# A change to a kernel

A Trainium2 kernel in Tile. Each change is traced through the code before it is run; then its result is given, and at the end why.

## The inputs

From the reference program:

~~~python
D_MODEL = 1024
BATCH = 1
SEQ = 512
DEPTH = 1
GLA_HEADS = 4
GLA_DK = 128
GLA_DV = 256
GLA_GATE_RANK = 16
GLA_TAU = 16.0
GLA_CHUNK = 64
NSA_HEADS = 8
NSA_GROUPS = 2
NSA_REP = NSA_HEADS // NSA_GROUPS
NSA_DH = 64
NSA_CMP_LEN = 32
NSA_CMP_STRIDE = 16
NSA_SLC_LEN = 64
NSA_N_SEL = 16
NSA_WINDOW = 512
NSA_Q_BLOCK = 128
D_FF = 2816
RMS_EPS = 1e-6
NEG = -1e30
GLA_QK_W = GLA_HEADS * GLA_DK
GLA_V_W = GLA_HEADS * GLA_DV
NSA_Q_W = NSA_HEADS * NSA_DH
NSA_KV_W = NSA_GROUPS * NSA_DH
NSA_GATE_W = NSA_HEADS * 3
IN_SPLITS = (GLA_QK_W, GLA_QK_W, GLA_V_W, GLA_V_W, GLA_GATE_RANK,
             NSA_Q_W, NSA_KV_W, NSA_KV_W, NSA_KV_W, NSA_KV_W, NSA_KV_W, NSA_KV_W,
             NSA_GATE_W, D_MODEL, D_MODEL)
IN_WIDTH = 4 * GLA_QK_W // 2 + 2 * GLA_V_W + GLA_GATE_RANK + NSA_Q_W + 6 * NSA_KV_W + NSA_GATE_W + 2 * D_MODEL
CHUNK = 64
MIX_WIDTH = D_MODEL
CONV_A_WIDTH = D_MODEL // 4
CONV_A_K = 3
CONV_B_WIDTH = D_MODEL // 4
CONV_B_K = 31
SB_HEAD_DIM = 64
def setup_inputs(seed=0):
    out = dict(first_inputs(seed))
    for name, value in second_inputs(seed + 1).items():
        if name != "x":
            out[name + "_2"] = value
    return out
def setup_inputs(seed=0):
    import zlib
    import numpy as np
    out = dict(_drawn_inputs(seed))
    spreads = {}
    factors = {'nsa_cmp_pe_k': 8.0,
     'g_attn_2': 4.689,
     'b_conv_b_2': 64.0,
     'ln_b_g_2': 64.0,
     'ln_b_b_2': 64.0,
     'g_ffn_2': 24.55,
     'g_final_2': 8.075}
    for name, (base, spread) in spreads.items():
        noise = np.random.default_rng([zlib.crc32(name.encode()), seed]).standard_normal(out[name].shape)
        drawn = base * np.exp(spread * noise) if base else spread * noise
        out[name] = jnp.asarray(drawn.astype(out[name].dtype))
    for name, factor in factors.items():
        out[name] = (out[name] * factor).astype(out[name].dtype)
    return out
~~~

## The kernel

This version passes the check below. Parts that the changes do not touch are left out, as marked.

~~~python
from contextlib import ExitStack
import concourse.bass as bass
import concourse.tile as tile
from concourse import mybir
from concourse._compat import with_exitstack
F32 = mybir.dt.float32
F32R = mybir.dt.float32r
BF16 = mybir.dt.bfloat16
I32 = mybir.dt.int32
AF = mybir.ActivationFunctionType
OP = mybir.AluOpType
AX = mybir.AxisListType
# ... lines 13 to 18 stand in the diff
    tc: tile.TileContext,
    x: bass.AP,
    norm_mix_pre: bass.AP,
# ... lines 22 to 24 left out
    w_in: bass.AP,
# ... lines 26 to 53 left out
):
    nc = tc.nc
    V, A, P = nc.vector, nc.scalar, nc.gpsimd
    mm = nc.tensor.matmul
# ... lines 58 to 60 left out
    w_in, gla_w_alpha2 = w_in[0], gla_w_alpha2[0]
    w_proj_gla, w_proj_nsa, w_out = w_proj_gla[0], w_proj_nsa[0], w_out[0]
    w_ffn_gate, w_ffn_up, w_ffn_down = w_ffn_gate[0], w_ffn_up[0], w_ffn_down[0]
    w_in_2, w_out_2, w_ff1_2, w_ff2_2 = w_in_2[0], w_out_2[0], w_ff1_2[0], w_ff2_2[0]
    H0, H1 = slice(0, 512), slice(512, 1024)
# ... lines 66 to 71 stand in the diff
    def load_x(t):
        xt = base.tile([128, 1024], F32, name="xt", tag=f"x{t}")
        nc.sync.dma_start(xt, x[t * 128:(t + 1) * 128, :])
        return xt
    def gain(src):
        g = base.tile([128, 1024], F32, name="gain", tag="gain", bufs=2)
# ... lines 78 to 97 stand in the diff
        hi = base.tile(shape, F32R, name="whi", tag="whi", bufs=4)
        lo = base.tile(shape, F32R, name="wlo", tag="wlo", bufs=4)
        A.copy(hi, st)
        lo_eng[0].tensor_tensor(out=lo, in0=st, in1=hi.bitcast(F32), op=OP.subtract)
        return hi, lo
    lo_eng = [V]
    def stage(shape):
        return base.tile(shape, F32, name="wst", tag="wst", bufs=4)
    def load(w, k0, kt, c0, n, step=1):
        st = stage([128, kt, n])
        if step == 1:
            nc.sync.dma_start(st, w[k0 * 128:(k0 + kt) * 128, c0:c0 + n].rearrange("(k p) c -> p k c", p=128))
        else:
            for i in range(kt):
                k = k0 + i * step
                nc.sync.dma_start(st[:, i], w[k * 128:(k + 1) * 128, c0:c0 + n])
        return split_w(st, [128, kt, n])
    def load_cols(w, c0, kt=8, n=128):
        return load(w, 0, kt, c0, n)
    def split_psum(hi, lo, src, scale=None):
        if scale is None:
            A.copy(hi, src)
            V.tensor_tensor(lo, src, hi.bitcast(F32), OP.subtract)
        else:
            A.activation(hi, src, AF.Copy, scale=scale)
            V.scalar_tensor_tensor(lo, src, scale, hi.bitcast(F32), OP.mult, OP.subtract)
    def proj_T(acc, w, hT, cols=slice(0, 128), ts=slice(0, 512)):
        wh, wl = w
        xh, xl = hT
        nk = wh.shape[1]
        for k in range(nk):
# ... lines 129 to 134 stand in the diff
            accs.append(ps(tag))
            ws.append(load_cols(w, c0))
            proj_T(accs[i], ws[i], hT, ts=slice(0, 256))
            if i in (0, 2):
                flush()
        for acc, w in zip(accs, ws):
            proj_T(acc, w, hT, ts=slice(256, 512))
        return accs
    def nat_mm(aT, acc, t, chunks, mid=lambda: None):
        s = slice(t * 128, (t + 1) * 128)
        seq = [(k, j, w) for ks, w in chunks for j, k in enumerate(ks)]
        for i, (k, j, (wh, wl)) in enumerate(seq):
            ah, al = aT(k)
            mm(acc, ah[:, s], wh[:, j, :], start=i == 0, stop=False)
            mm(acc, ah[:, s], wl[:, j, :], start=False, stop=False)
# ... lines 150 to 155 stand in the diff
    def nat_half(aT, w, ks, fin, half, c0=0):
        chunks = []
        for i in range(0, len(ks), 2):
            kk = ks[i:i + 2]
            chunks.append((kk, load(w, kk[0], len(kk), c0 + half * 512, 512, step=max(kk[-1] - kk[0], 1))))
        for t in range(4):
            acc = ps("mm", "nat")
            nat_mm(aT, acc, t, chunks, lambda: flush(2))
            fin(t, half, acc)
    def small(name, n=1, bufs=12):
        return base.tile([128, n], F32, name=name, tag=f"small{n}", bufs=bufs)
# ... lines 167 to 171 left out
        st[half] = sq
# ... lines 173 to 182 left out
    def new_hT():
        return (base.tile([128, 8, 512], F32R, name="hTh", tag="hTh"),
                base.tile([128, 8, 512], F32R, name="hTl", tag="hTl"))
    def norm_T(t, g, hT):
        xn = base.tile([128, 1024], F32, name="xn", tag="xn", bufs=2)
        st = {}
        for h in range(2):
            half_sq(X[t][:, HALF[h]], h, st)
        r = rstd2(st)
        for h in range(2):
            V.scalar_tensor_tensor(xn[:, HALF[h]], X[t][:, HALF[h]], r, g[:, HALF[h]], OP.mult, OP.mult)
        def to_hT():
            for h in range(2):
                tp = ps("pt", "tp").rearrange("p (k t) -> p k t", k=4)
                for k in range(4):
                    nc.tensor.transpose(tp[:, k, :], xn[:, (h * 4 + k) * 128:(h * 4 + k + 1) * 128], ident)
                s = (slice(None), slice(h * 4, h * 4 + 4), slice(t * 128, (t + 1) * 128))
                split_psum(hT[0][s], hT[1][s], tp)
        pending.append(to_hT)
    pending = []
    def flush(least=1):
        if len(pending) >= least:
            pending.pop(0)()
    def table(name):
        tc.keep_in_program_order(A.preload_act_table_set(name))
    OFF = dict(gq=0, gk=512, gv=1024, gr=2048, ga=3072, nq=3088, kc=3600, vc=3728, ks=3856,
               vs=3984, kw=4112, vw=4240, gate=4368, mg=4392, mn=5416)
# ... lines 210 to 218 stand in the diff
        def mk(name, dt=F32, shape=(128, 512), tag=None, bufs=1):
            return b.tile(list(shape), dt, name=name, tag=tag or name, bufs=bufs)
        return p, mk
    def close(p):
        p.__exit__(None, None, None)
    p1, to = pool("p1")
    VS = to("VS", F32R, (128, 4, 2, 2, 2, 64))
    VF = to("VF", shape=(128, 4, 64))
# ... lines 227 to 229 left out
    oN = to("oN", shape=(128, 4, 512))
    KC = to("KC", F32R, (128, 2, 2, 32))
    VCB = [to(f"vcb{g}", F32R, (128, 4, 2, 64)) for g in range(2)]
    P.memset(causal, 1)
# ... lines 234 to 247 stand in the diff
        V.tensor_copy(misc[:, t, :], acc[:, 256:NM])
# ... lines 249 to 254 stand in the diff
    nc.sync.dma_start(wa[0:16], gla_w_alpha2)
    nc.sync.dma_start(wa[16:17], gla_b_alpha)
    rst = tg("rst")
# ... lines 258 to 262 left out
    gng = to("gng", shape=(128, 2))
    nc.sync.dma_start(gng, gla_norm_g.rearrange("o (a p) -> p (o a)", p=128))
    vG = [base.tile([128, 1024], F32, name="vG", tag="gain" if t < 2 else "xn", bufs=2) for t in range(4)]
# ... lines 266 to 273 left out
    V.tensor_scalar(gates, gates, 1.0, 0.5, op0=OP.add, op1=OP.mult)
# ... lines 275 to 277 left out
    for hd in range(4):
# ... lines 279 to 283 left out
        A.activation(e, e, AF.Exp, scale=-1.0)
        A.activation(e, e, AF.Ln, bias=1.0)
        V.scalar_tensor_tensor(l, zp, 0.0, e, OP.min, OP.subtract)
        la.append(l)
    natural(hT_k, w_in, list(range(8)), fin_v, c0=OFF["gv"])
# ... lines 289 to 291 left out
        for k0 in (0, 4):
# ... lines 293 to 311 left out
        A.activation(eb, b, AF.Exp, scale=1.0 / 16)
        A.activation(enb, b, AF.Exp, scale=-1.0 / 16)
        V.tensor_tensor(ed.rearrange("p (c t) -> p c t", t=64), b3[:, :, 63:64].to_broadcast([128, 8, 64]), b3,
                        OP.subtract)
        A.activation(ed, ed, AF.Exp, scale=1.0 / 16)
# ... lines 317 to 348 left out
                o = ps("pt", "og")
# ... lines 350 to 368 left out
    for nm, s1, spe in (("k", nsa_cmp_w1_k, nsa_cmp_pe_k), ("v", nsa_cmp_w1_v, nsa_cmp_pe_v)):
# ... lines 370 to 373 left out
        pt = ps("pt", "pept")
# ... lines 375 to 386 left out
    def compress_in(nm):
        acc = ps()
        proj_T(acc, load_cols(w_in, OFF["kc" if nm == "k" else "vc"]), hT)
        Xc = to("Xc" + nm, shape=(128, 16, 2, 32), tag="SGp2" if nm == "k" else "SGp3")
        P.memset(Xc[:, :, :, 31:32], 0.0)
        for g in range(2):
            for a in range(2):
                src = acc[g * 64:(g + 1) * 64, :]
                src = bass.AP(tensor=src.tensor, offset=src.offset + a,
# ... lines 396 to 401 stand in the diff
               start=l == 0, stop=l == 15)
        th = tg("th", shape=(64, 64), bufs=2)
# ... lines 404 to 417 stand in the diff
            pv = ps("s", "pv")
            mm(pv[:, 0:64], hr.rearrange("p a n -> p (a n)"), w2v, start=True, stop=True)
# ... lines 420 to 432 stand in the diff
    P.iota(negd, pattern=[[1, 512]], base=-384, channel_multiplier=-1, allow_small_or_imprecise_dtypes=True)
    P.affine_select(out=negd, in_=negd, compare_op=OP.is_ge, fill=-BIG, base=384,
                    pattern=[[-1, 512]], channel_multiplier=1)
    PCT = [(tn(f"PCh{g}", F32R), tn(f"PCl{g}", F32R)) for g in range(2)]
    KH = {(br, g): tn(f"KH{br}{g}", F32R) for br in "sw" for g in range(2)}
    KL = {(br, g): tn(f"KL{br}{g}", F32R) for br in "sw" for g in range(2)}
    QSp = [base.tile([128, 2, 512], F32R, name="QSp", tag=f"x{i}") for i in range(4)]
    QS = [QSp[h // 2][:, h % 2] for h in range(8)]
    for i in range(4):
        acc = ps()
        proj_T(acc, load_cols(w_in, OFF["nq"] + i * 128), hT)
        for u in range(2):
            s, o = slice(u * 64, u * 64 + 64), slice(64 - u * 64, 128 - u * 64)
# ... lines 446 to 454 stand in the diff
            for u in range(2):
# ... lines 456 to 461 stand in the diff
    P.iota(negc, pattern=[[-128, 4], [16, 32]], base=31, channel_multiplier=-1,
           allow_small_or_imprecise_dtypes=True)
    P.affine_select(out=negc, in_=negc, compare_op=OP.is_ge, fill=-BIG, base=-31,
# ... lines 465 to 469 left out
    P.affine_select(out=valid, in_=valid, compare_op=OP.is_ge, fill=0.0, base=-31,
                    pattern=[[0, 1]], channel_multiplier=1)
    pct = [ps("pt", f"pct{g}") for g in range(2)]
    for j in range(4):
        sc = ps("s", "sc")
        s3 = sc.rearrange("p (h a n) -> p h a n", h=8, a=2)
# ... lines 476 to 481 stand in the diff
        V.tensor_tensor(tcx, tcx, s3[:, :, 0], OP.add)
        V.tensor_reduce(st[:, 0], tcx, axis=AX.X, op=OP.max)
        V.tensor_tensor(tcx, tcx, st[:, 0, :, None].to_broadcast([128, 8, 32]), OP.subtract)
        A.activation(tcx, tcx, AF.Exp)
        V.tensor_reduce(st[:, 1], tcx, axis=AX.X, op=OP.add)
        V.reciprocal(st[:, 2], st[:, 1])
        V.tensor_tensor(st[:, 2], st[:, 2], gview[:, j, :, 0], OP.mult)
        if j == 0:
            V.tensor_scalar(st[:, 2], st[:, 2], valid, None, op0=OP.mult)
        V.tensor_tensor(tcx, tcx, st[:, 2, :, None].to_broadcast([128, 8, 32]), OP.mult)
        for g in range(2):
            nc.tensor.transpose(pct[g][:, j * 128:(j + 1) * 128],
                                tcx[:, 4 * g:4 * g + 4, :].rearrange("p h n -> p (h n)"), ident)
    for g in range(2):
# ... lines 496 to 508 stand in the diff
            n = 128 * (j + 1)
            w = max(n, 256)
            sp = ps("s", "sp")
            q = QS[h][:, j * 128:(j + 1) * 128]
# ... lines 513 to 527 stand in the diff
            for j in range(b, 4):
                nc.tensor.transpose(pt[:, (j - b) * 128:(j - b + 1) * 128],
                                    tt[j][:, b * 128:(b + 1) * 128], ident)
            if b < 3:
# ... lines 532 to 578 stand in the diff
    ON = (t4("ONh", F32R, (128, 4, 512)), t4("ONl", F32R, (128, 4, 512)))
# ... lines 580 to 585 stand in the diff
            m = 2 * c + u
# ... lines 587 to 600 stand in the diff
        proj_T(acc, load_cols(w_proj_gla, m * 128), OG)
        V.scalar_tensor_tensor(SG[m], SG[m], 1.0, acc, OP.add, OP.mult)
        V.scalar_tensor_tensor(SG[m], SG[m], 0.5, SN[m], OP.mult, OP.add)
        mh, ml = t4(f"MXh{m}", F32R), t4(f"MXl{m}", F32R)
        A.activation(mh, SG[m], AF.Copy, scale=0.5)
        V.scalar_tensor_tensor(ml, SG[m], 0.5, mh.bitcast(F32), OP.mult, OP.subtract)
# ... lines 607 to 618 left out
    X = [load_x(t) for t in range(4)]
    hT = new_hT()
    g_ffn1 = gain(norm_ffn_pre)
    stat = [{} for _ in range(4)]
    def fin_mix(t, half, acc):
        post_norm_T(t, half, acc, [FX[t][:, 0], FX[t][:, 1]], g_post, g_ffn1, hT, stat[t], V)
# ... lines 625 to 630 stand in the diff
    V.tensor_copy(identb, ident)
    smask = tc3("smask", BF16, (128, 128))
    P.memset(smask, 0.0)
    P.affine_select(out=smask, in_=smask, compare_op=OP.is_gt, fill=-SBIG, base=0,
# ... lines 635 to 637 left out
    def conv_weights():
        for src, dst, k in ((w_conv_a_2, cwa, 3), (w_conv_b_2, cwb, 31)):
            cn = t2("cn", shape=(k, 256))
            nc.sync.dma_start(cn, src[0])
            for a in range(2):
                pt = ps("pt", "cwt")
# ... lines 644 to 646 left out
    for i, src in enumerate((b_conv_b_2, ln_b_g_2, ln_b_b_2)):
# ... lines 648 to 653 left out
    for gi, js in enumerate(groups):
# ... lines 655 to 657 left out
        for j in js:
            if gi == 0 and j < 2:
                ag, au = acc[2 * j], acc[2 * j + 1]
            else:
                ag, au = ps(), ps()
# ... lines 663 to 669 left out
            ah, al = t2("ah", F32R, bufs=10), t2("al", F32R, bufs=10)
            A.copy(ah, sg)
            V.tensor_tensor(al, sg, ah.bitcast(F32), OP.subtract)
            act[j] = (ah, al)
        last = gi == len(groups) - 1
        if last:
            hT = new_hT()
            g_next = gain(g_attn_2)
        def fin_ffn(t, half, acc, gi=gi, last=last):
            f = FA[t][:, HALF[half]]
            if gi == 0:
                A.copy(f, acc)
            else:
                V.tensor_tensor(f, f, acc, OP.add)
            if last:
                post_norm_T(t, half, f, [FA[t][:, H0], FA[t][:, H1]], g_post, g_next, hT, stat[t],
# ... lines 686 to 721 stand in the diff
            mm(z[:, 0:n], QF[i][r, j * 128:(j + 1) * 128], KF[i][r, 0:n], start=True, stop=False)
            mm(z[:, n - 128:n], identb, smask, start=False, stop=True)
            e = t3("sbe", bufs=3)
            L = t3("sbL", bufs=2)
            p = t3(f"sbP{j}", shape=(128, n), bufs=2)
            A.activation(e[:, 0:n], z[:, 0:n], AF.Abs)
            A.activation(e[:, 0:n], e[:, 0:n], AF.Exp, scale=-1.0)
            A.activation(e[:, 0:n], e[:, 0:n], AF.Ln, bias=1.0)
            V.scalar_tensor_tensor(L[:, 0:n], z[:, 0:n], 0.0, e[:, 0:n], OP.min, OP.subtract)
            V.tensor_tensor_scan(e[:, 0:n - 1][:, ::-1], z[:, 1:n][:, ::-1], L[:, 0:n - 1][:, ::-1], SBIG,
# ... lines 732 to 763 stand in the diff
        V.tensor_tensor(YL[k], src, YH[k].bitcast(F32), OP.subtract)
    cb = [t3(f"cb{a}") for a in range(2)]
    G = [t3(f"G{a}", shape=(128, 544)) for a in range(2)]
    def log_sigmoid(dst, src, e):
        A.activation(e, src, AF.Abs)
        A.activation(e, e, AF.Exp, scale=-1.0)
        A.activation(e, e, AF.Ln, bias=1.0)
        V.scalar_tensor_tensor(dst, src, 0.0, e, OP.min, OP.subtract)
    def sigmoid(src):
        th = t3("gth")
# ... lines 774 to 781 stand in the diff
    def conv_b(a, k):
        src = G[a][:, 2 + k:514 + k]
        if k == 0:
# ... lines 785 to 791 stand in the diff
            for a in range(2):
                nc.tensor.transpose(pt[:, a * 128:(a + 1) * 128], cb[a][:, t * 128:(t + 1) * 128], ident)
            st = t3("lst", bufs=2, shape=(128, 6))
            mv = t3("lmv", bufs=2, shape=(128, 2))
# ... lines 796 to 803 stand in the diff
                nc.tensor.transpose(yn[:, t * 128:(t + 1) * 128], ln[t][:, a * 128:(a + 1) * 128], ident)
            y = t3("lny", tag="gac")
            A.activation(y, yn, AF.Identity, scale=cvec[:, 1, a:a + 1], bias=cvec[:, 2, a:a + 1])
# ... lines 807 to 817 stand in the diff
        A.copy(c, pc)
        V.tensor_tensor(m[:, 32:544], c, ph, OP.mult)
        V.tensor_scalar(c, m[:, 30:542], cwa[:, a, 0:1], None, op0=OP.mult)
        V.scalar_tensor_tensor(c, m[:, 31:543], cwa[:, a, 1:2], c, OP.mult, OP.add)
        V.scalar_tensor_tensor(c, m[:, 32:544], cwa[:, a, 2:3], c, OP.mult, OP.add)
        V.tensor_tensor(c, c, pb, OP.mult)
        split_y(a, c)
    def fin_add(t, half, acc):
        V.tensor_tensor(X[t][:, HALF[half]], X[t][:, HALF[half]], acc, OP.add)
    taps = [(a, k) for a in range(2) for k in range(31)]
    def conv_taps(n):
        for _ in range(min(n, len(taps))):
            conv_b(*taps.pop(0))
    def yT(k):
        return YH[k], YL[k]
    accs = first_tiles([(w_in_2, 1280, "mm"), (w_in_2, 1792, "mm"), (w_in_2, 1024, "mm"), (w_in_2, 768, "s")])
# ... lines 834 to 862 stand in the diff
        fin_add(t, half, acc)
        if half:
            norm_T(t, g_next, hT)
# ... lines 866 to 871 stand in the diff
    xg = {}
    for gi in range(4):
        act = {}
        js = list(range(gi * 8, gi * 8 + 8))
        if gi == 0:
            first = first_tiles([(w_ff1_2, j * 128, "mm" if j < 3 else "s") for j in range(4)])
        for j in js:
# ... lines 879 to 886 left out
            ah, al = t4("ah", F32R, bufs=10), t4("al", F32R, bufs=10)
# ... lines 888 to 890 left out
        def fin_ff2(t, half, acc, gi=gi):
# ... lines 892 to 914 left out
def kernel(**inputs):
# ... lines 916 to 922 left out
    for name in _INS:
        a = _np.ascontiguousarray(inputs[name])
        arrays[f"in_{name}_dram"] = a
        args.append(nc.dram_tensor(f"in_{name}_dram", a.shape, _mybir.dt.from_np(a.dtype), kind="ExternalInput").ap())
    for i, (shape, dtype) in enumerate(_OUTS):
        dt = _mybir.dt.from_np(_np.dtype(dtype))
        args.append(nc.dram_tensor(f"out_{i}_dram", shape, dt, kind="ExternalOutput").ap())
# ... lines 930 to 934 left out
~~~

## The check

Each version is built for the chip and then run in the instruction-level simulator with its race detector on. The run must end, and the outputs must be finite and agree with the reference within bounds. A version can fail by a data race, a semaphore race, a deadlock, NaN or inf, wrong values, a read of memory that it has not written, or a refusal by the build. The simulator fills memory that was never written with NaN and refuses most reads of bytes that still belong to an earlier tile. Tile gives a tile its slot at its first write; tiles of one tag take their slots in the order in which the code first writes them, while other ready work may be reordered; a deadlock over slots is found when the kernel is built.

## Change 1, to the kernel above

~~~diff
--- before.py
+++ after.py
@@ -13,6 +13,7 @@
 PSUM = bass.MemoryType.PSUM
 BIG = 1.0e30
 SBIG = 2.0 ** 100
+DBG = {}
 @with_exitstack
 def kernel_body(
     ctx: ExitStack,
@@ -66,6 +67,9 @@
     HALF = (H0, H1)
     base = ctx.enter_context(tc.tile_pool(name="base", bufs=1))
     psum = ctx.enter_context(tc.tile_pool(name="psum", bufs=1, space=PSUM))
+    def tap(name, ap):
+        if name in DBG:
+            nc.sync.dma_start(DBG[name], ap)
     BANKS = dict(mm=3, s=2, pt=2, o=1)
     def ps(tag="mm", name="ps"):
         return psum.tile([128, 512], F32, name=name, tag=tag, bufs=BANKS[tag])
@@ -78,20 +82,17 @@
         nc.sync.dma_start(g, src.to_broadcast([128, 1024]))
         return g
     X = [load_x(0)]
-    grow = base.tile([1, 1024], F32, name="grow", tag="xn", bufs=2)
-    nc.sync.dma_start(grow, norm_mix_pre)
-    X += [load_x(t) for t in range(1, 4)]
-    row1 = base.tile([1, 128], F32, name="row1")
-    V.memset(row1, 1.0)
-    g_pre = base.tile([128, 1024], F32, name="gain", tag="gain", bufs=2)
-    for h in range(2):
-        gp = ps("pt", "gp")
-        mm(gp, row1, grow[:, HALF[h]], start=True, stop=True)
-        V.tensor_copy(g_pre[:, HALF[h]], gp)
+    g_pre = gain(norm_mix_pre)
+    X.append(load_x(1))
     ident = base.tile([128, 128], F32, name="ident")
     P.memset(ident, 0.0)
     P.affine_select(out=ident, in_=ident, compare_op=OP.not_equal, fill=1.0, base=0,
                     pattern=[[-1, 128]], channel_multiplier=1)
+    zero = base.tile([128, 512], BF16, name="zero", tag="wst", bufs=4)
+    V.memset(zero, 0.0)
+    warm = ps("s", "warm")
+    for _ in range(16):
+        mm(warm, zero[:, 0:128], zero, start=True, stop=True)
     nhalf = base.tile([128, 4], F32, name="nhalf")
     P.memset(nhalf, -0.5)
     def split_w(st, shape):
@@ -129,6 +130,15 @@
             mm(acc[:, ts], wh[:, k, cols], xh[:, k, ts], start=k == 0, stop=False)
             mm(acc[:, ts], wh[:, k, cols], xl[:, k, ts], start=False, stop=False)
             mm(acc[:, ts], wl[:, k, cols], xh[:, k, ts], start=False, stop=k == nk - 1)
+    def steps(gen, n=1):
+        for _ in range(n):
+            next(gen, None)
+    def k_steps(acc, w, hT):
+        for k in range(8):
+            mm(acc, w[0][:, k], hT[0][:, k], start=k == 0, stop=False)
+            mm(acc, w[0][:, k], hT[1][:, k], start=False, stop=False)
+            mm(acc, w[1][:, k], hT[0][:, k], start=False, stop=k == 7)
+            yield
     def first_tiles(tiles):
         accs, ws = [], []
         for i, (w, c0, tag) in enumerate(tiles):
@@ -150,6 +160,22 @@
             mm(acc, al[:, s], wh[:, j, :], start=False, stop=i == len(seq) - 1)
             if i == 1:
                 mid()
+    def nat_steps(aT, acc, t, chunks):
+        s = slice(t * 128, (t + 1) * 128)
+        seq = [(k, j, w) for ks, w in chunks for j, k in enumerate(ks)]
+        for i, (k, j, (wh, wl)) in enumerate(seq):
+            ah, al = aT(k)
+            mm(acc, ah[:, s], wh[:, j, :], start=i == 0, stop=False)
+            mm(acc, ah[:, s], wl[:, j, :], start=False, stop=False)
+            mm(acc, al[:, s], wh[:, j, :], start=False, stop=i == len(seq) - 1)
+            yield
+    def half_steps(aT, w, ks, fin, half):
+        chunks = [(ks[i:i + 2], load(w, ks[i], 2, half * 512, 512, step=ks[i + 1] - ks[i]))
+                  for i in range(0, len(ks), 2)]
+        for t in range(4):
+            acc = ps("mm", "nat")
+            yield from nat_steps(aT, acc, t, chunks)
+            fin(t, half, acc)
     def natural(aT, w, ks, fin, c0=0):
         for half in range(2):
             nat_half(aT, w, ks, fin, half, c0)
@@ -210,9 +236,6 @@
     hT = new_hT()
     def hT_k(k):
         return hT[0][:, k], hT[1][:, k]
-    for t in range(4):
-        norm_T(t, g_pre, hT)
-        flush()
     def pool(name):
         p = tc.tile_pool(name=name, bufs=1)
         b = p.__enter__()
@@ -234,14 +257,16 @@
     P.affine_select(out=causal, in_=causal, compare_op=OP.is_ge, fill=0, base=0,
                     pattern=[[1, 128]], channel_multiplier=-1)
     NM = 296
+    ks = ((0, 3), (3, 3), (6, 2))
     wm = []
-    for k0, kt in ((0, 3), (3, 3), (6, 2)):
+    for k0, kt in ks:
         st = stage([128, kt, NM])
+        rows = w_in[k0 * 128:(k0 + kt) * 128].rearrange("(k p) c -> p k c", p=128)
         for c0, n, src in ((0, 128, OFF["vs"]), (128, 128, OFF["vw"]), (256, 16, OFF["ga"]), (272, 24, OFF["gate"])):
-            nc.sync.dma_start(st[:, :, c0:c0 + n], w_in[k0 * 128:(k0 + kt) * 128, src:src + n]
-                              .rearrange("(k p) c -> p k c", p=128))
-        wm.append((list(range(k0, k0 + kt)), split_w(st, [128, kt, NM])))
-    for t in range(4):
+            nc.sync.dma_start(st[:, :, c0:c0 + n], rows[:, :, src:src + n])
+        wm.append(st)
+    X += [load_x(t) for t in (2, 3)]
+    def products(t):
         acc = ps("mm" if t < 3 else "s")
         nat_mm(hT_k, acc[:, 0:NM], t, wm)
         src = acc[:, 0:256].rearrange("p (b g d) -> p b g d", b=2, g=2)
@@ -249,6 +274,19 @@
         split_psum(VS[:, t, :, :, 0, :], VS[:, t, :, :, 1, :], src)
         if t == 3:
             A.copy(VF.rearrange("p a d -> p (a d)"), acc[:, 0:256])
+    norm_T(0, g_pre, hT)
+    flush()
+    wm = [(list(range(k0, k0 + kt)), split_w(st, [128, kt, NM])) for (k0, kt), st in zip(ks, wm)]
+    norm_T(1, g_pre, hT)
+    flush()
+    norm_T(2, g_pre, hT)
+    products(0)
+    norm_T(3, g_pre, hT)
+    flush()
+    products(1)
+    flush()
+    products(2)
+    products(3)
     pg, tg = pool("p1g")
     wa = tg("wa", shape=(17, 512), tag="kns")
     alrT = tg("alrT", shape=(17, 512), tag="gb")
@@ -396,6 +434,7 @@
                               ap=[list(src.ap[0]), [2, 16], [16, 31]])
                 V.tensor_tensor(Xc[a * 64:(a + 1) * 64, :, g, 0:31], src,
                                 pe[nm][a * 64:(a + 1) * 64, :, None].to_broadcast([64, 16, 31]), OP.add)
+        yield
         hp = ps("s", "hp")
         for l in range(16):
             mm(hp[0:64, 0:64], w1[nm][:, l, :], Xc[:, l].rearrange("p g n -> p (g n)"),
@@ -404,14 +443,17 @@
         A.activation(th, hp[0:64, 0:64], AF.Tanh, scale=0.5)
         V.scalar_tensor_tensor(th, th, 1.0, hp[0:64, 0:64], OP.add, OP.mult)
         V.tensor_scalar(th, th, 0.5, None, op0=OP.mult)
-        return th
+        compressed[nm] = th
+    compressed = {}
     def compress_k():
-        hid_k = compress_in("k")
+        yield from compress_in("k")
+        hid_k = compressed["k"]
         pk = ps("s", "pk")
         mm(pk[:, 0:64], w2k.rearrange("e a d -> e (a d)"), hid_k, start=True, stop=True)
         split_psum(KC[:, :, 0, :], KC[:, :, 1, :], pk[:, 0:64].rearrange("p (g n) -> p g n", g=2))
     def compress_v():
-        hid_v = compress_in("v")
+        yield from compress_in("v")
+        hid_v = compressed["v"]
         for g in range(2):
             hr = tg("hr", shape=(64, 4, 32), bufs=2)
             V.tensor_copy(hr, hid_v[:, None, g * 32:(g + 1) * 32].to_broadcast([64, 4, 32]))
@@ -420,13 +462,15 @@
             for a in range(4):
                 split_psum(VCB[g][:, a, 0, :], VCB[g][:, a, 1, :], pv[:, 0:64], scale=blk[:, a:a + 1])
     rGs = {}
+    comp = iter(())
     for hd in range(4):
         rGs[hd] = r_proj(hd)
+        for _ in comp:
+            pass
         gla_head(hd)
-        if hd == 1:
-            compress_k()
-        if hd == 2:
-            compress_v()
+        comp = compress_k() if hd == 1 else compress_v() if hd == 2 else iter(())
+        next(comp, None)
+    tap("oG", vG[1])
     close(pg)
     pn, tn = pool("p1n")
     negd = tn("negd")
@@ -446,9 +490,13 @@
             q = QS[2 * i + u]
             A.activation(q[s], acc[s], AF.Copy, scale=0.125)
             V.scalar_tensor_tensor(q[o], acc[s], 0.125, q[s].bitcast(F32), OP.mult, OP.subtract)
-    for br, nm in (("s", "ks"), ("w", "kw")):
+    def nsa_keys(br, nm):
         acc = ps()
-        proj_T(acc, load_cols(w_in, OFF[nm]), hT)
+        w = load_cols(w_in, OFF[nm])
+        for k in range(8):
+            for i, (a, b) in enumerate(((0, 0), (0, 1), (1, 0))):
+                mm(acc, w[a][:, k], hT[b][:, k], start=k + i == 0, stop=k == 7 and i == 2)
+                yield
         for g in range(2):
             s = slice(g * 64, g * 64 + 64)
             kh, kl = KH[br, g], KL[br, g]
@@ -456,6 +504,8 @@
                 A.copy(kh[u * 64:u * 64 + 64], acc[s])
             for u in range(2):
                 V.tensor_tensor(kl[u * 64:u * 64 + 64], acc[s], kh[s].bitcast(F32), OP.subtract)
+    steps(nsa_keys("s", "ks"), 25)
+    window_keys = nsa_keys("w", "kw")
     pb, tb = pool("p1b")
     biasc = tb("biasc", shape=(128, 4, 8, 32))
     negc = tb("negc", shape=(128, 4, 32))
@@ -476,6 +526,7 @@
         for h in range(8):
             mm(s3[:, h], QS[h][:, j * 128:(j + 1) * 128], KC[:, h // 4].rearrange("p a n -> p (a n)"),
                start=True, stop=True)
+            steps(window_keys)
         tcx = tb("tcx", shape=(128, 8, 32), bufs=4)
         st = tb("cst", shape=(128, 3, 8), bufs=4)
         V.tensor_tensor(tcx, s3[:, :, 1], biasc[:, j], OP.add)
@@ -496,13 +547,15 @@
         split_psum(PCT[g][0], PCT[g][1], pct[g])
     close(pb)
     SGp = [to("SGp", shape=(128, 2, 512), tag=f"SGp{i}") for i in range(4)]
-    SG = [SGp[m // 2][:, m % 2] for m in range(8)]
     pS, tS = pool("p1s")
     def pv_evac(o, dst, tmp):
         A.copy(tmp, o[64:128])
         V.tensor_tensor(dst, o[0:64], tmp, OP.add)
-    def nsa_branch(h, bi, br, bias, o):
-        g = h // 4
+    def nsa_scores(h, bi):
+        g, br = h // 4, "sw"[bi]
+        if bi == 0:
+            bias[0] = tS("bias")
+            A.activation(bias[0], negd, AF.Copy, scale=2.0 ** -(h + 1))
         st = tS("nst", shape=(128, 4, 4), bufs=4)
         tt = []
         for j in range(4):
@@ -513,15 +566,36 @@
             mm(sp[:, 0:w], q, KH[br, g][:, 0:w], start=True, stop=False)
             mm(sp[:, 0:w], q, KL[br, g][:, 0:w], start=False, stop=True)
             p = tS(f"P{j}", shape=(128, n), bufs=3)
-            V.tensor_tensor_reduce(out=p, in0=sp[:, 0:n], in1=bias[:, 384 - 128 * j:512], scale=1.0,
+            V.tensor_tensor_reduce(out=p, in0=sp[:, 0:n], in1=bias[0][:, 384 - 128 * j:512], scale=1.0,
                                    scalar=-3.0e38, op0=OP.add, op1=OP.max, accum_out=st[:, 0, j:j + 1])
             V.tensor_scalar(st[:, 1, j:j + 1], st[:, 0, j:j + 1], -1.0, None, op0=OP.mult)
             A.activation(p, p, AF.Exp, bias=st[:, 1, j:j + 1], accum_out=st[:, 2, j:j + 1])
             tt.append(p)
+            yield
         V.reciprocal(st[:, 3], st[:, 2])
         V.tensor_tensor(st[:, 3], st[:, 3], gview[:, :, h, 1 + bi], OP.mult)
-        for j in range(4):
+        for j in (3, 2, 1, 0):
             V.tensor_scalar(tt[j], tt[j], st[:, 3, j:j + 1], None, op0=OP.mult)
+        weights[h, bi] = tt
+        yield
+    def nsa_values(h, bi):
+        g = h // 4
+        tt = weights.pop((h, bi))
+        parts = []
+        def products():
+            b, rhs = parts.pop(0)
+            if b == 3:
+                if bi == 0:
+                    o[0] = ps("o", "o")
+                    lhs = VCB[g][:, h % 4].rearrange("p a d -> p (a d)")
+                    mm(o[0], lhs, PCT[g][0], start=True, stop=False)
+                    mm(o[0], lhs, PCT[g][1], start=False, stop=False)
+                mm(o[0][0:64, b * 128:512], VF[:, 2 * bi + g, :], rhs[0], start=False, stop=False)
+                return
+            lhs = VS[:, b, bi, g].rearrange("p a d -> p (a d)")
+            for i in range(2):
+                mm(o[0][:, b * 128:512], lhs, rhs[i][:, 0:512 - 128 * b], start=False,
+                   stop=bi == 1 and b == 0 and i == 1)
         for b in (3, 2, 1, 0):
             n = 512 - 128 * b
             pt = ps("pt", "pt")
@@ -532,47 +606,54 @@
                 ph = tS("PTh", F32R, bufs=2)
                 pl = tS("PTl", F32R, bufs=2)
                 split_psum(ph[:, 0:n], pl[:, 0:n], pt[:, 0:n])
-                lhs = VS[:, b, bi, g].rearrange("p a d -> p (a d)")
-                mm(o[:, b * 128:512], lhs, ph[:, 0:n], start=False, stop=False)
-                mm(o[:, b * 128:512], lhs, pl[:, 0:n], start=False, stop=bi == 1 and b == 0)
+                parts.append((b, (ph, pl)))
             else:
                 pf = tS("PTf", shape=(128, 128), bufs=2)
                 A.copy(pf, pt[:, 0:n])
-                mm(o[0:64, b * 128:512], VF[:, 2 * bi + g, :], pf, start=False, stop=False)
-    def nsa_head(h):
-        g = h // 4
-        bias = tS("bias")
-        A.activation(bias, negd, AF.Copy, scale=2.0 ** -(h + 1))
-        o = ps("o", "o")
-        lhs = VCB[g][:, h % 4].rearrange("p a d -> p (a d)")
-        mm(o, lhs, PCT[g][0], start=True, stop=False)
-        mm(o, lhs, PCT[g][1], start=False, stop=False)
-        for bi, br in enumerate("sw"):
-            nsa_branch(h, bi, br, bias, o)
-        i, u = h // 2, h % 2
-        pv_evac(o, oN[u * 64:u * 64 + 64, i], tS("pvt", shape=(64, 512)))
-    def merge_gate(nm, m, dst):
-        acc = ps()
-        proj_T(acc, load_cols(w_in, OFF[nm] + m * 128), hT)
-        A.activation(dst, acc, AF.Tanh, scale=0.5)
-    SN = []
-    def fill_gate(nm):
-        if nm == "mg":
-            m = next(mg)
-            merge_gate(nm, m, SG[m])
-            return
-        m = len(SN)
-        pair = SNp[-1] if m % 2 else base.tile([128, 2, 512], F32, name="SNp", tag=f"x{m // 2}")
-        SNp.append(pair)
-        SN.append(pair[:, m % 2])
-        merge_gate(nm, m, SN[m])
-    SNp, mg = [], iter(range(8))
-    for h, fill in enumerate(("mg mg", "mg mg", "mg mn", "mg mn", "mg mn", "mg mn", "mn", "mn")):
-        nsa_head(h)
-        for nm in fill.split():
-            fill_gate(nm)
-    fill_gate("mn")
-    fill_gate("mn")
+                parts.append((b, (pf,)))
+            yield
+            if b < 3:
+                products()
+            yield
+        products()
+        if bi:
+            i, u = h // 2, h % 2
+            pv_evac(o[0], oN[u * 64:u * 64 + 64, i], tS("pvt", shape=(64, 512)))
+        yield
+    bias, o, weights = [None], [None], {}
+    def merge_gates():
+        for nm in MERGE.split():
+            m = len(SG) if nm == "mg" else len(SN)
+            if nm == "mg":
+                dst = SGp[m // 2][:, m % 2]
+            else:
+                if m % 2 == 0:
+                    SNp.append(base.tile([128, 2, 512], F32, name="SNp", tag=f"x{m // 2}"))
+                dst = SNp[-1][:, m % 2]
+            (SG if nm == "mg" else SN).append(dst)
+            acc = ps()
+            w = load_cols(w_in, OFF[nm] + m * 128)
+            yield from k_steps(acc, w, hT)
+            A.activation(dst, acc, AF.Tanh, scale=0.5)
+    SG, SN, SNp = [], [], []
+    MERGE = "mg mg mg mn mn mg mg mn mn mg mg mn mn mg mn mn"
+    gates_left = merge_gates()
+    units = [(h, bi) for h in range(8) for bi in range(2)]
+    steps(nsa_scores(0, 0), 5)
+    for i, u in enumerate(units):
+        scores = nsa_scores(*units[i + 1]) if i < 15 else iter(())
+        values = nsa_values(*u)
+        for j in range(4):
+            steps(values)
+            steps(gates_left)
+            if j or i < 6:
+                steps(gates_left)
+            steps(scores)
+            steps(values)
+        steps(values)
+        steps(scores)
+    tap("oN", oN[:, 1])
+    steps(gates_left, 999)
     close(pS)
     close(pn)
     p4, t4 = pool("p1m")
@@ -580,6 +661,7 @@
     for i in range(4):
         A.copy(ON[0][:, i], oN[:, i])
         V.tensor_tensor(ON[1][:, i], oN[:, i], ON[0][:, i].bitcast(F32), OP.subtract)
+    OG = new_hT()
     for c in range(4):
         w = load_cols(w_proj_nsa, c * 256, kt=4, n=256)
         for u in range(2):
@@ -587,14 +669,10 @@
             acc = ps()
             proj_T(acc, w, ON, cols=slice(u * 128, (u + 1) * 128))
             V.scalar_tensor_tensor(SN[m], SN[m], 1.0, acc, OP.add, OP.mult)
-    OG = new_hT()
-    for hd in range(4):
-        for a in range(2):
             tp = ps("pt", "tp")
-            c = hd * 256 + a * 128
             for p in range(4):
-                nc.tensor.transpose(tp[:, p * 128:(p + 1) * 128], vG[p][:, c:c + 128], ident)
-            split_psum(OG[0][:, hd * 2 + a], OG[1][:, hd * 2 + a], tp, scale=gng[:, a:a + 1])
+                nc.tensor.transpose(tp[:, p * 128:(p + 1) * 128], vG[p][:, m * 128:(m + 1) * 128], ident)
+            split_psum(OG[0][:, m], OG[1][:, m], tp, scale=gng[:, u:u + 1])
     MXh, MXl = [], []
     for m in range(8):
         acc = ps()
@@ -625,6 +703,8 @@
     natural(lambda k: (MXh[k], MXl[k]), w_out, list(range(8)), fin_mix)
     close(p4)
     close(p1)
+    for t in range(4):
+        tap(f"x1_{t}", X[t])
     pc, tc3 = pool("pc")
     p2, t2 = pool("p2")
     identb = tc3("identb", BF16, (128, 128))
@@ -686,36 +766,42 @@
                             V if half else P)
         natural(lambda k, act=act: act[k], w_ffn_down, js, fin_ffn)
     close(p2)
+    for t in range(4):
+        tap(f"x2_{t}", X[t])
     p3, t3 = pool("p3")
     YH = [t3(f"YH{k}", F32R) for k in range(8)]
     YL = [t3(f"YL{k}", F32R) for k in range(8)]
     QF, KF = {}, {}
     VB = [base.tile([128, 8, 2, 64], F32R, name="VB", tag="gain" if t < 2 else "xn", bufs=2) for t in range(4)]
     VB3 = t3("VB3", shape=(128, 8, 64))
-    def proj_tile(w, c0):
-        acc = ps()
-        proj_T(acc, load_cols(w, c0), hT)
-        return acc
-    def pair_qk(i, accs=None):
-        acc = accs[0] if accs else proj_tile(w_in_2, 1280 + i * 128)
+    def tile_steps(accs, c0):
+        accs.append(ps())
+        yield from k_steps(accs[-1], load_cols(w_in_2, c0), hT)
+    def pair_qk(i, accs):
+        QF[i], KF[i] = t3("QF", bufs=2), t3("KF", bufs=2)
+        A.activation(QF[i], accs[0], AF.Copy, scale=0.125)
+        A.copy(KF[i], accs[1])
+    def pair_steps(i):
+        accs = []
+        yield from tile_steps(accs, 1280 + i * 128)
         QF[i] = t3("QF", bufs=2)
-        A.activation(QF[i], acc, AF.Copy, scale=0.125)
-        acc = accs[1] if accs else proj_tile(w_in_2, 1792 + i * 128)
+        A.activation(QF[i], accs[0], AF.Copy, scale=0.125)
+        yield from tile_steps(accs, 1792 + i * 128)
         KF[i] = t3("KF", bufs=2)
-        A.copy(KF[i], acc)
-    def v_proj():
+        A.copy(KF[i], accs[1])
+    def v_steps():
         chunks = [([k, k + 1], load(w_in_2, k, 2, 2304, 512)) for k in range(0, 8, 2)]
         for t in range(4):
             acc = ps()
-            nat_mm(hT_k, acc, t, chunks)
+            yield from nat_steps(hT_k, acc, t, chunks)
             src = acc.rearrange("p (h d) -> p h d", h=8)
             split_psum(VB[t][:, :, 0, :], VB[t][:, :, 1, :], src)
             if t == 3:
                 A.copy(VB3, src)
-    def sb_head(h):
+    def sb_scores(h):
         i, u = h // 2, h % 2
         r = slice(u * 64, u * 64 + 64)
-        pts = []
+        sticks[h] = []
         for j in range(4):
             n = 128 * (j + 1)
             z = ps("s", "z")
@@ -732,32 +818,50 @@
                                  OP.add, OP.subtract)
             P.memset(p[:, n - 1:n], 0.0)
             A.activation(p[:, 0:n - 1], e[:, 0:n - 1], AF.Exp, scale=-1.0)
-            pts.append(p)
+            sticks[h].append(p)
+            yield
+    def sb_values(h):
+        i, u = h // 2, h % 2
+        r = slice(u * 64, u * 64 + 64)
+        pts = sticks.pop(h)
         o = ps("o", "o")
+        parts = []
+        def products(b, ph, pl):
+            if b == 3:
+                mm(o[0:64, 384:512], VB3[:, h, :], ph, start=False, stop=False)
+                return
+            lhs = VB[b][:, h].rearrange("p a d -> p (a d)")
+            mm(o[:, b * 128:512], lhs, ph[:, 0:512 - 128 * b], start=b == 0, stop=False)
+            if b:
+                mm(o[:, b * 128:512], lhs, pl[:, 0:512 - 128 * b], start=False, stop=False)
         for b in range(4):
             n = 512 - 128 * b
             pt = ps("pt", "pt")
             for j in range(b, 4):
                 nc.tensor.transpose(pt[:, (j - b) * 128:(j - b + 1) * 128], pts[j][:, b * 128:(b + 1) * 128], ident)
             if b < 3:
-                ph, pl = t3("PTh", F32R, bufs=2), t3("PTl", F32R, tag="PTl0" if b == 0 else "PTl")
+                ph = t3("PTh", F32R, bufs=2)
+                pl = t3("PTl0", F32R) if b == 0 else t3("PTl", F32R, bufs=2)
                 split_psum(ph[:, 0:n], pl[:, 0:n], pt[:, 0:n])
-                lhs = VB[b][:, h].rearrange("p a d -> p (a d)")
-                mm(o[:, b * 128:512], lhs, ph[:, 0:n], start=b == 0, stop=False)
-                if b:
-                    mm(o[:, b * 128:512], lhs, pl[:, 0:n], start=False, stop=False)
-                else:
-                    pl0 = pl
+                parts.append((b, ph, pl))
+                pl0 = pl if b == 0 else pl0
             else:
                 pf = t3("PTf", shape=(128, 128))
                 A.copy(pf, pt[:, 0:n])
-                mm(o[0:64, b * 128:512], VB3[:, h, :], pf, start=False, stop=False)
+                parts.append((b, pf, None))
+            yield
+            if b:
+                products(*parts.pop(0))
+            yield
+        products(*parts.pop(0))
         mm(o, VB[0][:, h].rearrange("p a d -> p (a d)"), pl0, start=False, stop=True)
         if u == 0:
             sby[0] = t3("sby")
         pv_evac(o, sby[0][r], t3("pvt", shape=(64, 512)))
         if u:
             split_y(4 + i, sby[0])
+        yield
+    sticks = {}
     sby = [None]
     def split_y(k, src):
         A.copy(YH[k], src)
@@ -774,8 +878,13 @@
         log_sigmoid(th, src, th)
         A.activation(th, th, AF.Exp)
         return th
-    def glu(a, accs=None):
-        ag, av = accs or (proj_tile(w_in_2, 1024 + a * 128), proj_tile(w_in_2, 768 + a * 128))
+    def glu_steps(a):
+        accs = []
+        yield from tile_steps(accs, 1024 + a * 128)
+        yield from tile_steps(accs, 768 + a * 128)
+        glu(a, accs)
+    def glu(a, accs):
+        ag, av = accs
         P.memset(G[a][:, 0:32], 0.0)
         th = sigmoid(ag)
         V.tensor_tensor(G[a][:, 32:544], th, av, OP.mult)
@@ -785,7 +894,7 @@
             V.tensor_scalar(cb[a], src, cwb[:, a, 0:1], cvec[:, 0, a:a + 1], op0=OP.mult, op1=OP.add)
         else:
             V.scalar_tensor_tensor(cb[a], src, cwb[:, a, k:k + 1], cb[a], OP.mult, OP.add)
-    def ln_b():
+    def ln_steps():
         ln = []
         for t in range(4):
             pt = ps("pt", "lt")
@@ -796,8 +905,9 @@
             V.bn_stats(out=st, in_=pt[:, 0:256])
             V.bn_aggr(out=mv, in_=st)
             rs = rstd_of(mv[:, 1:2], 1, LN_EPS)
-            ln.append(t3("lnn", shape=(128, 256), bufs=4))
+            ln.append(G[t // 2][:, t % 2 * 256:t % 2 * 256 + 256])
             V.tensor_scalar(ln[t], pt[:, 0:256], mv[:, 0:1], rs, op0=OP.subtract, op1=OP.mult)
+            yield
         for a in range(2):
             yn = ps("s", "yn")
             for t in range(4):
@@ -807,11 +917,12 @@
             th = sigmoid(y)
             V.tensor_tensor(th, th, y, OP.mult)
             split_y(2 + a, th)
-    def gate_a(a):
-        pc, ph, pb = ps(), ps(), ps()
-        proj_T(pc, load_cols(w_in_2, 256 + a * 128), hT)
-        proj_T(ph, load_cols(w_in_2, 512 + a * 128), hT)
-        proj_T(pb, load_cols(w_in_2, a * 128), hT)
+            yield
+    def gate_steps(a):
+        accs = []
+        for c0 in (256, 512, 0):
+            yield from tile_steps(accs, c0 + a * 128)
+        pc, ph, pb = accs
         c = t3("gac")
         m = t3("gam", shape=(128, 544))
         P.memset(m[:, 0:32], 0.0)
@@ -834,29 +945,35 @@
     pair_qk(0, accs[:2])
     table("natural_log_exp_and_others")
     glu(0, accs[2:])
-    v_proj()
-    sb_head(0)
-    conv_taps(10)
-    glu(1)
-    sb_head(1)
-    conv_taps(12)
-    pair_qk(1)
-    sb_head(2)
-    conv_taps(12)
-    pair_qk(2)
-    sb_head(3)
-    conv_taps(14)
-    pair_qk(3)
-    sb_head(4)
-    conv_taps(14)
-    sb_head(5)
-    gate_a(0)
-    ln_b()
-    sb_head(6)
-    gate_a(1)
-    sb_head(7)
-    nat_half(yT, w_out_2, [4, 5, 0, 2], fin_add, 0)
-    nat_half(yT, w_out_2, [1, 3, 6, 7], fin_add, 0)
+    def sequence(*gens):
+        for g in gens:
+            yield from g
+    fill = sequence(v_steps(), pair_steps(1), glu_steps(1), pair_steps(2), pair_steps(3), gate_steps(0),
+                    gate_steps(1), half_steps(yT, w_out_2, [4, 5, 0, 1], fin_add, 0))
+    scores = sb_scores(0)
+    for j in range(4):
+        steps(scores)
+        steps(fill, 8)
+        conv_taps(2)
+    norm_b = ln_steps()
+    for h in range(8):
+        scores = sb_scores(h + 1) if h < 7 else iter(())
+        values = sb_values(h)
+        for j in range(4):
+            steps(values)
+            steps(fill, 2)
+            conv_taps(2)
+            if h == 5:
+                steps(norm_b, 2)
+            steps(scores)
+            steps(values)
+            steps(fill, 2)
+            conv_taps(1)
+        steps(values)
+    steps(fill, 999)
+    nat_half(yT, w_out_2, [2, 3, 6, 7], fin_add, 0)
+    for k in (0, 2, 4, 7):
+        tap(f"YH{k}", YH[k].bitcast(F32))
     hT = new_hT()
     g_next = gain(g_ffn_2)
     def fin_out2(t, half, acc):
@@ -866,6 +983,8 @@
     nat_half(yT, w_out_2, list(range(8)), fin_out2, 1)
     close(p3)
     close(pc)
+    for t in range(4):
+        tap(f"x3_{t}", X[t])
     p4, t4 = pool("p4")
     g_fin = gain(g_final_2.rearrange("(o n) -> o n", o=1))
     stat = [{} for _ in range(4)]
~~~

### Trace

1. Hunks in order.
 - `DBG = {}`, `tap`: a DMA only for names in DBG.
 - Head: `gain(norm_mix_pre)` replaces the row-broadcast matmul. `zero` (bf16, tag `wst`) feeds 16 matmuls into `warm` (bank tag `s`).
 - `k_steps`, `nat_steps`, `half_steps`: generators over matmul chains; `steps` advances a generator.
 - norm/`products` interleaved; tags `xn`, `wst`, `whi`, `pt`, `mm`.
 - `compress_in` becomes a generator.
 - `nsa_keys` generator, with the window keys inside the compressed scores.
 - `nsa_scores`/`nsa_values`/`merge_gates`; tags `P{j}`, `PTh`, `PTl`, `x{i}`, bank `o`.
 - OG transposes merged into the NSA projection loop.
 - p3: `pair_steps`, `v_steps`, `sb_scores`/`sb_values`, `glu_steps`, `ln_steps` (storage in `G`), `gate_steps`, a new driver with `conv_taps`.

2. Taps. `if name in DBG` is false for an empty dict, so no instruction is added.

3. Head. `zero` takes one of four `wst` slots and the three `wm` stages take the rest. `V.memset(zero, 0.0)` precedes the matmuls that read it. bf16 operands writing an fp32 bank are legal, and `warm` has no reader. The removed `row1`/`grow` have no printed reader left.

4. Does any `products(t)` read hT before its transposes are written? Order: norm 0, flush; norm 1, flush; norm 2 (pending T2); products(0); norm 3 (pending T2, T3); flush gives T2; products(1); flush gives T3; products(2), products(3). Token blocks 2 and 3 are written before use, and two `xn` tiles are live at most.

5. Compression. hd=1 starts k up to the yield, and hd=2 drains it with `for _ in comp: pass`. v starts at hd=2 and drains at hd=3. Both finish before `close(pg)`; `compressed[nm] = th` is written before `hid_k`/`hid_v` read it.

6. Keys. Each `nsa_keys` has 24 yields. `steps(nsa_keys("s", "ks"), 25)` reaches the evacuation. The window version gets 4*8 = 32 steps, so it finishes before `nsa_scores` reads KH["w"].

7. NSA units. Scores have 5 yields and get 4+1 steps, so `weights[h, bi]` is set before the unit's values begin. Values have 9 yields and get 8+1. `o[0]` is allocated at b=3, bi=0 and evacuated at the end of bi=1. PTh has two slots: at b=0 the third tile reuses the b=2 slot, whose product was issued during the b=1 pair of steps.

8. Does SN overwrite queries still needed? SNp and QSp share `x0..x3`. A gate with index g is evacuated at step 8(g+1)+1. SN pairs begin at g = 3, 7, 11, 14, that is steps 33, 65, 97, 121. Units 0 to 5 give 8 steps and later ones 7, so these fall in units 4, 8, 12 and the final drain. The last query reads for the head pairs are scores of units 3, 7, 11, 15, issued in iterations 2, 6, 10, 14. The writes come later each time.

9. OG. With m = 2c+u, `vG[p][:, m * 128:...]` matches the old hd*256+a*128, and `gng[:, u:u + 1]` the old a. The hT gate readers finish at `steps(gates_left, 999)`, ahead of the first OG write.

10. p3 fill counts. `nat_steps` yields 8 per t, so `v_steps` yields at nexts 1 to 32. pair 1: 33 to 48. glu 1: 49 to 64. `glu(a, accs)` runs after the last yield of its second tile, hence only in next 65. pair 2: 65 to 80; pair 3: 81 to 96; the gates: 97 to 144; half: 145 to 176.
 The driver issues 4*8 = 32 nexts before the head loop, then 4*(2+2) = 16 per head: h=0 covers 33 to 48, h=1 covers 49 to 64, h=2 begins with 65.

11. QF/KF. KF[1] is written in next 49, ahead of `steps(scores)` for head 2 in h=1. KF[2] comes in next 81 before scores(4), and KF[3] in next 97 before scores(6). QF[2] (next 73) reuses QF[0] after scores 0 and 1. These orders hold.

12. Does a convolution tap reach channel half a=1 before `glu(1)`? `taps` holds 31 entries with a=0, then (1,0) as the 32nd. Pre-loop: 4*2 = 8 taps. Each head runs `conv_taps(2)` and `conv_taps(1)` four times, which is 12. After h=0 the count is 20; after h=1 it is 32.
 The 32nd is therefore popped by the last `conv_taps(1)` of h=1, j=3, right after `steps(fill, 2)` has issued nexts 63 and 64. `glu(1)` has not run.

13. What that tap does: `src = G[a][:, 2 + k:514 + k]` with a=1, k=0 gives G[1][:, 2:514], and `V.tensor_scalar(cb[a], src, cwb[:, a, 0:1], cvec[:, 0, a:a + 1], ...)` reads it. Writers of G[1] are `P.memset(G[a][:, 0:32], 0.0)` and `V.tensor_tensor(G[a][:, 32:544], th, av, OP.mult)`, both inside `glu`, and later `ln_steps` at h=5. All are traced after this read. In the old driver `glu(1)` followed only 10 taps. Dependency tracking cannot turn a read traced before a write into a read after it, so the tap consumes a tile with no earlier write. The remaining 30 taps of a=1 run in h=2 onward, after next 65, but accumulate onto that cb[1].

14. Remaining p3. In h=5, `norm_b` gets 8 steps against 6 yields. All 62 taps are gone by h=4 (8+60 = 68), so reusing G for the normalized rows does not meet a tap. YH[0], YH[1], YH[4], YH[5] are produced before their projection at next 145.

15. Weighing. Every other order checked holds by count. The read of G[1] one next before its first write is fixed by the Python issue order, so no schedule avoids it. The expected first symptom is a read of unwritten memory in tile G1; NaN in cb[1] would be the downstream effect. A refusal at build over a tile with no earlier write is the less likely form.

Verdict before the run: it reads memory that it has not written, or goes out of bounds (chance of passing: 4 in 100).

### Result

The version read memory that it had not written, or went out of bounds.

~~~text
RuntimeError: Attempt to read data for sbuf tensor G1_7388 (id: 994) accessed memory that's potentially conflicting with
  - al_6892 (line 243, id: 905)
  - ah_6960 (line 243, id: 913)
~~~

## Trying a fix

Steps 12 and 13 found this fault. The tensor read, G1_7388 (id 994), is G[1]; al_6892 and ah_6960 (line 243, ids 905 and 913) are earlier tiles on its unwritten bytes. The 32nd tap must come after next 65. Fewer taps before the head loop keep the projection order.

~~~diff
--- before.py
+++ after.py
@@ -955,5 +955,5 @@
         steps(scores)
         steps(fill, 8)
-        conv_taps(2)
+        conv_taps(1)
     norm_b = ln_steps()
     for h in range(8):
~~~

Tap totals become 4 before the heads, then 16 and 28 after h=0 and h=1. In h=2 the first `steps(fill, 2)` issues next 65 and runs `glu(1)` before the 32nd tap. The risk is at the other end: `ln_steps` overwrites G at h=5. After h=3 the total is 52, and h=4 offers 12 more, so all 62 are done. Projection counts stay unchanged; a hidden numerical or slot fault remains possible. Chance of passing: 90 in 100.

The patched version passed the check.

By the counts, the 32nd tap now follows `glu(1)`, and the pass agrees with that. It was not run on a chip. The patch cures the fault: the first write of G[1] precedes its first read. It gives up only four of the eight taps issued before the head loop, which come later. `conv_taps` and `fill` are still joined by counts alone, and so are the last taps and the reuse of G by `ln_steps`. Hunks that no run tested alone are not proven.

## Why change 1 failed

A tile has to be written, in the order the code issues, before it is read; the rule is the check's, which refuses most reads of bytes still belonging to an earlier tile. Before the change, plain calls gave that order: `glu(1)` stood ahead of the taps that needed G[1]. A chip would be harmed (not run): the code issues the read before the write, so `cb[1]` starts from stale bytes.

The trace in hindsight. The forecast was right. Steps 12 and 13 decided it, and they hold. One count in step 10 is false: `nat_steps` yields once per k, and `half_steps` gets four k's there, so the half projection takes 16 steps, 145 to 160, not 145 to 176. Nothing in the verdict rests on it. Step 15's doubt between a run-time refusal and a build refusal is settled: the message is a refused read. Its remark on NaN in `cb[1]` stays open, since the run stopped first and the bytes named were those of `al` and `ah`. The patched version passed with only the tap count changed, so no second fault was hidden from the check. The verdict did not rest on left-out lines.

To carry over. When straight-line calls become generators advanced by counts, count for each consumer the step that writes its buffer; code after a generator's last yield runs only at the following `next`.
